# A change to a kernel

A Trainium2 kernel in Tile. Each change is traced through the code before it is run; then its result is given, and at the end why.

## The inputs

From the reference program:

~~~python
D_MODEL = 1024
BATCH = 1
SEQ = 512
DEPTH = 1
CTX_LEN = 256
GRID_W = 64
EPS = 1e-6
MIX_WIDTH = D_MODEL
GLA_WIDTH = MIX_WIDTH // 2
DIFF_WIDTH = MIX_WIDTH - GLA_WIDTH
GLA_HEADS = 4
GLA_DV = GLA_WIDTH // GLA_HEADS
GLA_DK = GLA_DV // 2
GLA_QK = GLA_HEADS * GLA_DK
GLA_GATE_RANK = 16
GLA_GATE_NORM = 16.0
GLA_CHUNK = 64
DIFF_HEADS = 4
DIFF_DV = DIFF_WIDTH // DIFF_HEADS
DIFF_DH = DIFF_DV // 2
ROPE_BASE = 10000.0
ROPE_AXIS_DIM = DIFF_DH // 2
Q_BLOCK = 128
FFN_HIDDEN = ((8 * D_MODEL // 3 + 255) // 256) * 256
IN_SIZES = (GLA_QK, GLA_QK, GLA_WIDTH, GLA_WIDTH, 2 * GLA_GATE_RANK, DIFF_WIDTH, DIFF_WIDTH, DIFF_WIDTH)
W_IN_COLS = sum(IN_SIZES)
CHUNK = 64
D_FF = 2816
A_HEADS = 8
A_HEAD_DIM = 64
A_Q_W = A_HEADS * A_HEAD_DIM
IDX_HEADS = 8
IDX_DIM = 64
TOPK_MAX = 256
B_HEADS = 8
QK_NOPE = 64
QK_ROPE = 32
V_DIM = 64
Q_LORA = 384
KV_LORA = 256
B_V_W = B_HEADS * V_DIM
ROPE_THETA = 10000.0
NUM_BUCKETS = 32
MAX_DISTANCE = 128
IN_COLS = sum(IN_SIZES_2)
def setup_inputs(seed=0):
    out = dict(first_inputs(seed))
    for name, value in second_inputs(seed + 1).items():
        if name != "x":
            out[name + "_2"] = value
    return out
def setup_inputs(seed=0):
    import zlib
    import numpy as np
    out = dict(_drawn_inputs(seed))
    spreads = {}
    factors = {'b_mod': 3.929,
     'norm1_g': 8.0,
     'gla_gate_bias': 8.0,
     'gla_norm_g': 8.0,
     'diff_q_norm_g': 8.0,
     'diff_k_norm_g': 8.0,
     'diff_lambda_q': 8.0,
     'diff_lambda_k': 8.0,
     'diff_norm_g': 36.022,
     'norm2_g': 8.0,
     'b_ada_2': 4.072,
     'g_ffn1_2': 8.0,
     'g_mix_2': 7.828,
     'g_cq_2': 8.0,
     'w_uq_2': 3.414,
     'g_ckv_2': 8.0,
     'w_uk_2': 3.861,
     'rel_bias_2': 20.722,
     'g_ffn2_2': 7.447}
    for name, (base, spread) in spreads.items():
        noise = np.random.default_rng([zlib.crc32(name.encode()), seed]).standard_normal(out[name].shape)
        drawn = base * np.exp(spread * noise) if base else spread * noise
        out[name] = __import__('jax').numpy.asarray(drawn.astype(out[name].dtype))
    for name, factor in factors.items():
        out[name] = (out[name] * factor).astype(out[name].dtype)
    return out
~~~

## The kernel

This version passes the check below. Parts that the changes do not touch are left out, as marked.

~~~python
from contextlib import ExitStack
from itertools import islice
import numpy as np
import concourse.bass as bass
import concourse.tile as tile
from concourse import mybir
from concourse._compat import with_exitstack
F32 = mybir.dt.float32
F32R = mybir.dt.float32r
BF16 = mybir.dt.bfloat16
I32 = mybir.dt.int32
U8 = mybir.dt.uint8
AF = mybir.ActivationFunctionType
ALU = mybir.AluOpType
AX = mybir.AxisListType
NT = 512
NCX = 256
KD = 8
EPS = 1e-6
BIG = 1.0e30
TAKEN = -3.0e38
LEVELS = (64, 32, 16, 8, 4, 2, 1)
GROUPS = ((0, 8), (8, 7), (15, 7))
NHID = 22
NA, NE, ND = 14, 4, 20
PG, PB, PC = 2, 4, 2
def _bucket_steps():
    n_at = list(range(0, 8)) + [8, 12, 16, 23, 32, 46, 64, 91]
    order, steps = [15], [-float(1 << 30)]
    for b in range(14, -1, -1):
        order.append(b)
        steps.append(-(n_at[b + 1] - 1.0))
    for b in range(1, 16):
        order.append(16 + b)
        steps.append(float(n_at[b]))
    return order, steps
# ... lines 37 to 74 left out
_CONST_A = ("ident", "perm", "dmask", "freq", "steps", "q4mask")
def _feat(v):
    v = np.asarray(v)
    v = v.reshape(v.shape[:-1] + (v.shape[-1] // 128, 128))
    return np.moveaxis(v, -1, 0)
def _rows(w, kt):
    w = np.asarray(w)
    m = w.shape[1] // 128
    return np.ascontiguousarray(w.reshape(kt, 128, m, 128).transpose(2, 1, 0, 3)).reshape(m, 128, kt * 128)
def _modw(w):
    w = np.asarray(w)
    n = w.shape[1] // 1024
    return np.ascontiguousarray(w.reshape(8, 128, n, 8, 4, 32).transpose(2, 0, 1, 4, 3, 5)).reshape(n, 8, 128, 1024)
_SMALLS = (
# ... lines 89 to 92 left out
def pack(inp):
# ... lines 94 to 111 left out
    order, _ = _bucket_steps()
# ... lines 113 to 118 left out
    sm["rb"] = np.tile(rb, (4, 1))
    sm["rb_prev"] = np.tile(rp, (4, 1))
# ... lines 121 to 136 left out
    def tokw(v, per):
        kt, n = v.shape[0] // 128, v.shape[1]
        return np.ascontiguousarray(v.reshape(kt // per, per, 128, n).transpose(0, 2, 1, 3)).reshape(kt // per, 128, per * n)
# ... lines 140 to 147 left out
    def ffn(a, b, name):
        t = _rows(a, 8)
        out[name + "_in"] = np.ascontiguousarray(t.reshape(2, NHID, 128, 1024).transpose(1, 2, 0, 3)).reshape(NHID, 128, 2048)
        for i, (k0, n) in enumerate(GROUPS):
            out[f"{name}_out{i}"] = _rows(b[k0 * 128:(k0 + n) * 128], n)
# ... lines 153 to 170 left out
def kernel_body(ctx: ExitStack, tc: tile.TileContext, A: dict, out: bass.AP, dbg=None):
    nc = tc.nc
    V, SC, PE, GP = nc.vector, nc.scalar, nc.tensor, nc.gpsimd
    const = ctx.enter_context(tc.tile_pool(name="const", bufs=1))
    sp = ctx.enter_context(tc.tile_pool(name="s", bufs=1))
    sq_p = ctx.enter_context(tc.tile_pool(name="sq", bufs=5))
    wr = ctx.enter_context(tc.tile_pool(name="wr", bufs=3))
    wh = ctx.enter_context(tc.tile_pool(name="wh", bufs=4))
    wl = ctx.enter_context(tc.tile_pool(name="wl", bufs=4))
    dram = ctx.enter_context(tc.tile_pool(name="dram", bufs=1, space=bass.MemoryType.DRAM))
    tiny = ctx.enter_context(tc.tile_pool(name="tiny", bufs=12))
    ps_p = ctx.enter_context(tc.tile_pool(name="ps", bufs=1, space=bass.MemoryType.PSUM))
    def S(name, dt=F32):
        return sp.tile([128, 1024], dt, tag="a", name=name, bufs=NA)
    def E(name, dt=F32):
        return sp.tile([128, 1024], dt, tag="e", name=name, bufs=NE)
    def D(name, dt=F32):
        return sp.tile([128, 1024], dt, tag="d", name=name, bufs=ND)
    def SQ(name):
        return sq_p.tile([128, 256], F32, tag="sq", name=name)
    def T(name, n=4, dt=F32):
        t = tiny.tile([128, 16], dt, tag="t", name=name)
        return t[:, :n]
    def M(name, n=8):
        t = tiny.tile([128, 16], F32, tag="m", name=name, bufs=8)
        return t[:, :n]
    def G(name="g"):
        return ps_p.tile([128, 512], F32, tag="g", name=name, bufs=PG)
    def B(name="a"):
        return ps_p.tile([128, 512], F32, tag="b", name=name, bufs=PB)
    def C(name="c"):
        return ps_p.tile([128, 512], F32, tag="c", name=name, bufs=PC)
    def see(name, ap):
        if dbg is not None and name in dbg:
            nc.sync.dma_start(out=dbg[name], in_=ap)
    c3 = const.tile([128, 24], F32, name="c3")
    nc.scalar.dma_start(out=c3, in_=A["c3"])
    widths = {"ident": 128, "perm": 128, "dmask": 32, "freq": 16, "steps": 1, "q4mask": 32}
    ca = const.tile([128, sum(widths.values())], F32, name="ca")
# ... lines 210 to 215 left out
    smalls = const.tile([128, sum(w for _, w in _SMALLS)], F32, name="smalls")
# ... lines 217 to 222 left out
    def x_tiles(src, queue):
        xs[:] = [D(f"x{i}") for i in range(4)]
        for i in range(4):
            queue.dma_start(out=xs[i], in_=src[:, 2 * i:2 * i + 2, :])
    def xk(k):
        return xs[k // 2][:, (k % 2) * 512:(k % 2) * 512 + 512]
# ... lines 229 to 232 left out
    ones = const.tile([128, 128], F32, name="ones")
    V.memset(ones, 1.0)
    csil = const.tile([128, 24], F32, name="csil")
    SC.activation(csil, c3, AF.Silu)
    modx = const.tile([128, 48], F32, name="modx")
    modc = const.tile([128, 16], F32, name="modc")
    mod2 = const.tile([128, 72], F32, name="mod2")
    def mod_raw(src):
        raw = wr.tile([128, 1024], F32, tag="raw", name="raw")
        nc.sync.dma_start(out=raw, in_=src)
        return raw
    def mod_close(ps, dst, bias):
        t = SQ("modt")
        q8 = lambda a: a.rearrange("p (q r) -> p q r", r=32)
        V.tensor_tensor(q8(t), q8(ps), cs["dmask"].unsqueeze(1).to_broadcast([128, 8, 32]), op=ALU.mult)
        r = T("modr", 8)
        V.tensor_reduce(r, q8(t), axis=AX.X, op=ALU.add)
        V.tensor_tensor(dst, r, bias, op=ALU.add)
    def mod_mm(p, lhsT, src, first, last):
        for g in range(4):
            PE.matmul(p[32 * g:32 * g + 32, :256], lhsT=lhsT, rhs=src[:, 256 * g:256 * g + 256],
                      start=first, stop=last, tile_position=(0, 32 * g))
    def mod_vec(src, ci, dst, bias, pool=False):
        acc = D("macc")
        for k in range(KD):
# ... lines 258 to 271 left out
    def load_w(src, n):
        raw = wr.tile([128, 1024], F32, tag="raw", name="raw")
        nc.sync.dma_start(out=raw[:, :n], in_=src)
        hi = wh.tile([128, 1024], F32R, tag="hi", name="hi")
        lo = wl.tile([128, 1024], F32R, tag="lo", name="lo")
        SC.copy(hi[:, :n], raw[:, :n])
        V.tensor_tensor(lo[:, :n], raw[:, :n], hi[:, :n].bitcast(F32), op=ALU.subtract)
        return hi, lo
    def mm3(ps, whi, wlo, xh, xl, first, last):
        PE.matmul(ps, lhsT=whi, rhs=xh, start=first, stop=False)
        PE.matmul(ps, lhsT=whi, rhs=xl, start=False, stop=False)
        PE.matmul(ps, lhsT=wlo, rhs=xh, start=False, stop=last)
    def mul(w, kt, ps, f, mc=128):
        hi, lo = w
        for k in range(kt):
            c = slice(k * mc, k * mc + mc)
            xh, xl = f(k)
            mm3(ps, hi[:, c], lo[:, c], xh, xl, k == 0, k == kt - 1)
    def half(f, hf):
        return lambda k: tuple(a[:, hf * 256:hf * 256 + 256] for a in f(k))
    def proj(src, kt, jobs):
        w = load_w(src, kt * 128)
        for ps, f in jobs:
            mul(w, kt, ps, f)
    def proj_halves(srcs, kt, outs, f):
        ws = [load_w(s, kt * 128) for s in srcs]
        for hf in range(2):
            for k in range(kt):
                c = slice(k * 128, k * 128 + 128)
                xh, xl = half(f, hf)(k)
                for (hi, lo), ps in zip(ws, outs):
                    mm3(ps[:, hf * 256:hf * 256 + 256], hi[:, c], lo[:, c], xh, xl, k == 0, k == kt - 1)
    def proj_tok(src, kt, per, n, toks):
        us = [load_w(src[u], per * n) for u in range(kt // per)]
        for f, evac in toks:
            ps = G("ptok")
            for k in range(kt):
                xh, xl = f(k)
                hi, lo = us[k // per]
                c = slice((k % per) * n, (k % per) * n + n)
                PE.matmul(ps[:, :n], lhsT=xh, rhs=hi[:, c], start=k == 0, stop=False)
                PE.matmul(ps[:, :n], lhsT=xh, rhs=lo[:, c], start=False, stop=False)
                PE.matmul(ps[:, :n], lhsT=xl, rhs=hi[:, c], start=False, stop=k == kt - 1)
            evac(ps[:, :n])
            yield
    def emit(*gens):
        for g in gens:
            for _ in g:
                pass
    def chain(*gens):
        for g in gens:
            yield from g
    def step(g, n):
        for _ in islice(g, n):
            pass
    def pipeline(units, fill=None, n=0):
        live, units = [], iter(units)
# ... lines 329 to 340 left out
    def split(dst_hi, dst_lo, src):
        SC.copy(dst_hi, src)
        V.tensor_tensor(dst_lo, src, dst_hi.bitcast(F32), op=ALU.subtract)
    def rsq(v, n):
        y, t = T("rsy", n), T("rst", n)
        V.tensor_scalar(y.bitcast(I32), v.bitcast(I32), -0.5, 1597463007.0, op0=ALU.mult, op1=ALU.add)
        for _ in range(3):
            V.scalar_tensor_tensor(t, y, -0.5, y, op0=ALU.mult, op1=ALU.mult)
            V.tensor_tensor(t, t, v, op=ALU.mult)
            V.scalar_tensor_tensor(y, t, 1.5, y, op0=ALU.add, op1=ALU.mult)
        return y
    def norm_factor(src, name):
        acc = SQ("nacc")
        for k in range(KD):
            if k == 0:
                SC.activation(acc, src(k), AF.Square)
            else:
                sq = SQ("nsq")
                SC.activation(sq, src(k), AF.Square)
                V.tensor_tensor(acc, acc, sq, op=ALU.add)
        ps = B("nps")
        for t in range(2):
            PE.matmul(ps[:, t:t + 1], lhsT=acc[:, t * 128:t * 128 + 128], rhs=ones[:, 0:1], start=True, stop=True)
        v = T("nv", 2)
        V.tensor_scalar(v, ps[:, 0:2], 1.0 / 1024, EPS, op0=ALU.mult, op1=ALU.add)
        y = rsq(v, 2)
        dg = SQ("ndg")
        V.tensor_tensor(dg.rearrange("p (t i) -> p t i", t=2), ident.unsqueeze(1).to_broadcast([128, 2, 128]),
                        y.unsqueeze(2).to_broadcast([128, 2, 128]), op=ALU.mult)
        pr = B("nbc")
        PE.matmul(pr[:, :256], lhsT=ones, rhs=dg, start=True, stop=True)
        return pr[:, :256]
    def modulated(ks, src, r, gs, sh, dst):
        for k in ks:
            t = SQ("mt")
            V.scalar_tensor_tensor(t, src(k), gs[:, k:k + 1], r, op0=ALU.mult, op1=ALU.mult)
            hi, lo = dst(k)
            SC.activation(hi, t, AF.Identity, bias=sh[:, k:k + 1])
            V.scalar_tensor_tensor(lo, t, sh[:, k:k + 1], hi.bitcast(F32), op0=ALU.add, op1=ALU.subtract)
    def gains(g, scale, name):
        t = const.tile([128, 8], F32, name=name)
        V.scalar_tensor_tensor(t, scale, 1.0, g, op0=ALU.add, op1=ALU.mult)
        return t
    def pair(t):
        return t[:, 0:512], t[:, 512:1024]
    def xh_(hf):
        return lambda k: xk(k)[:, hf * 256:hf * 256 + 256]
    def norm_x(g, scale, sh, name):
        h, gs = [], []
        def go(hf):
            if not h:
                gs.append(gains(g, scale, name))
                h.extend(D(f"h{k}", F32R) for k in range(KD))
            r = norm_factor(xh_(hf), f"r{hf}")
            modulated(range(KD), xh_(hf), r, gs[0], sh, half(lambda k: pair(h[k]), hf))
        return (lambda k: pair(h[k])), go
    def add_out(ps, m, gate, hf=None):
        x = xk(m) if hf is None else xh_(hf)(m)
        V.scalar_tensor_tensor(x, ps, gate[:, m:m + 1], x, op0=ALU.mult, op1=ALU.add)
    def out_gemm(srcs, kt, f2, gate, after, halves=False):
        if not halves:
            for m in range(KD):
                if m < 4 or after is None:
                    ps = G("dn")
                    proj(srcs[m], kt, [(ps, f2(None))])
                    add_out(ps, m, gate)
        else:
            for m in range(4):
                w = load_w(srcs[m], kt * 128)
                ps = G("dn")
                for hf in range(2):
                    mul(w, kt, ps[:, hf * 256:hf * 256 + 256], f2(hf))
                add_out(ps, m, gate)
        if after is not None:
            ms = range(4, KD)
            ws = [load_w(srcs[m], kt * 128) for m in ms]
            for hf in range(2):
                for m, w in zip(ms, ws):
                    ps = B("dn")
                    mul(w, kt, ps[:, :256], f2(hf))
                    add_out(ps[:, :256], m, gate, hf)
                after(hf)
    def by_half(f):
        return lambda hf: f if hf is None else half(f, hf)
    background = []
    def bg():
        while background:
            try:
                next(background[0])
                return
            except StopIteration:
                background.pop(0)
    def ffn(name, h, gate, after):
        for gi, (k0, n) in enumerate(GROUPS):
            hid = []
            for i in range(n):
# ... lines 437 to 454 left out
                for _ in range((2 * (i > 2), 3, 2)[gi]):
                    bg()
            out_gemm(A[f"{name}_out{gi}"], n, by_half(lambda k: pair(hid[k])), gate, after if gi == 2 else None)
    gs_c = const.tile([128, 8], F32, name="gs_c")
    gs_1 = const.tile([128, 8], F32, name="gs_1")
    hx = [D(f"hx{k}", F32R) for k in range(KD)]
    hcp = [D(f"hc{k}", F32R) for k in range(4)]
    hx_k = lambda k: pair(hx[k])
    def hc_k(k):
        b = (k % 2) * 512
        return hcp[k // 2][:, b:b + 256], hcp[k // 2][:, b + 256:b + 512]
    ctx_k = lambda k: cT[k // 4][:, (k % 4) * 256:(k % 4) * 256 + 256]
    facs = [norm_factor(ctx_k, "rc")] + [norm_factor(xh_(hf), "rx") for hf in range(2)]
    fsb = []
    for i, f in enumerate(facs):
        t = SQ(f"fac{i}")
        V.tensor_copy(t, f)
        fsb.append(t)
    for hq in range(2):
        pv = [G("modp") for _ in range(2)]
        for k in range(KD):
            raw = mod_raw(A["w_mod0"][hq, k])
            for v in range(2):
                PE.matmul(pv[v][0:2], lhsT=csil[:, k:16:8], rhs=raw[:, v * 512:v * 512 + 512], start=k == 0, stop=k == KD - 1)
        row = S("mrow")
        for v in range(2):
            (SC.copy if v else V.tensor_copy)(row[0:2, v * 512:v * 512 + 512], pv[v][0:2])
        pt = B("mrT")
        for i in range(8):
# ... lines 484 to 493 left out
        for hf in range(2):
# ... lines 495 to 497 left out
    c4 = lambda t: t.rearrange("p (c i) -> p c i", i=128)
# ... lines 499 to 508 left out
    nbias = const.tile([128, 4], F32, name="nbias")
# ... lines 510 to 520 left out
        V.tensor_scalar(t, u, 30.0, None, op0=ALU.min)
# ... lines 522 to 524 left out
        SC.activation(t, t, AF.Ln, bias=1.0)
    for t, u in zip(ga, gu):
        V.tensor_tensor(u, u, t, op=ALU.max)
    cf, eb, cec = S("cf"), S("eb"), S("cec")
    tb = const.tile([128, 8], F32, name="tb")
# ... lines 530 to 537 left out
    V.tensor_tensor(eb, eb, gu[1], op=ALU.subtract)
# ... lines 539 to 543 left out
        ps, pc = G(), G()
# ... lines 545 to 548 left out
        ps = G()
        proj(A["w_fm"][2 + m], KD, [(ps, hx_k)])
        SC.activation(gq[:, m * 512:m * 512 + 512], ps, AF.Copy, scale=0.125)
    def tok_k(t):
        if t < 2:
            return lambda k: tuple(a[:, t * 128:t * 128 + 128] for a in hc_k(k))
        return lambda k: tuple(a[:, (t - 2) * 128:(t - 2) * 128 + 128] for a in hx_k(k))
    def tok_store(dst):
        def put(t):
            return lambda ps: SC.copy(dst[t // 2][:, (t % 2) * 512:(t % 2) * 512 + 512], ps)
        return [(tok_k(t), put(t)) for t in range(6)]
# ... lines 560 to 563 left out
    dec = const.tile([128, 16], F32, name="dec")
    SC.activation(dec[:, 0:8], c4(cf)[:, :, 127], AF.Exp, scale=-1.0 / 16)
    SC.activation(dec[:, 8:16], tb, AF.Exp, scale=-1.0 / 16)
    st = []
    def state(srcs, prev, a, dst):
        kk = S("ktok")
        ps = B("kT")
        i = 0
        for k_ap, _ in srcs:
# ... lines 573 to 576 left out
        ps = B("st")
# ... lines 578 to 608 left out
        V.tensor_tensor(c4(kx[0]), cl_b, c4(cf), op=ALU.subtract)
        SC.activation(kx[0], kx[0], AF.Exp, scale=-1.0 / 16)
        SC.activation(kx[1], eb, AF.Exp, scale=-1.0 / 16)
# ... lines 612 to 621 left out
    lev = const.tile([128, 896], U8, name="lev")
# ... lines 623 to 625 left out
    at = [S(f"at{i}") for i in range(2)]
    def block(e, cp, i):
        j, p = divmod(i, 2)
        ch = 2 * cp + j
        return slice(64 * e, 64 * e + 64), slice(p * 512 + ch * 128, p * 512 + ch * 128 + 128), (p, ch)
# ... lines 631 to 662 left out
    def levels():
        for li, h in enumerate(LEVELS + (0,)):
            level(li, h)
            yield
# ... lines 667 to 669 left out
        SC.activation(qf, cf, AF.Exp, scale=-1.0 / 16)
        V.tensor_tensor(qf, qf, gq, op=ALU.mult)
        V.tensor_tensor(c4(qb), tb_b, c4(eb), op=ALU.subtract)
        SC.activation(qb, qb, AF.Exp, scale=-1.0 / 16)
        V.tensor_tensor(qb, qb, gq, op=ALU.mult)
# ... lines 675 to 694 left out
    dng = const.tile([128, 2], F32, name="dng")
# ... lines 696 to 701 left out
    lam = const.tile([128, 4], F32, name="lam")
# ... lines 703 to 713 left out
    g8 = lambda t: t.rearrange("p (g f) -> p g f", f=64)
    def normed(ps, which, t, scale2, dst_=None):
        n = E("dn_")
        SC.activation(n[:, 512:1024], ps, AF.Square)
        v = T("dv", 8)
        V.tensor_reduce(v, g8(n[:, 512:1024]), axis=AX.X, op=ALU.add)
        V.tensor_scalar(v, v, 1.0 / 64, EPS, op0=ALU.mult, op1=ALU.add)
        y = rsq(v, 8)
        if scale2 != 1.0:
            V.tensor_scalar(y, y, scale2, None, op0=ALU.mult)
        a = n[:, 0:512]
        if t >= 2:
            cosb = rope[:, which * 512 + (t - 2) * 64:which * 512 + (t - 2) * 64 + 64]
            sinb = rope[:, which * 512 + 256 + (t - 2) * 64:which * 512 + 256 + (t - 2) * 64 + 64]
            V.tensor_tensor(g8(a), g8(ps), cosb.unsqueeze(1).to_broadcast([128, 8, 64]), op=ALU.mult)
            for x in range(2):
                dst = n[:, 512:1024].rearrange("p (g x u f) -> p g x u f", x=2, u=2, f=16)
                sv = sinb.rearrange("p (x u f) -> p x u f", x=2, u=2)
                pv = ps.rearrange("p (g x u f) -> p g x u f", x=2, u=2, f=16)
                for u in range(2):
                    V.tensor_tensor(dst[:, :, x, u, :], pv[:, :, x, 1 - u, :],
                                    sv[:, x, u, :].unsqueeze(1).to_broadcast([128, 8, 16]), op=ALU.mult)
            V.tensor_tensor(a, a, n[:, 512:1024], op=ALU.add)
        else:
            V.tensor_tensor(g8(a), g8(ps), gqk[:, 128:192].unsqueeze(1).to_broadcast([128, 8, 64]), op=ALU.mult)
        a2 = a if dst_ is None else dst_
        V.tensor_tensor(g8(a2), g8(a), y.unsqueeze(2).to_broadcast([128, 8, 64]), op=ALU.mult)
        return a2
    def flip(a):
        pt = B("dnT")
        for hd in range(4):
            PE.transpose(pt[:, hd * 128:hd * 128 + 128], a[:, hd * 128:hd * 128 + 128], ident)
        return pt
    rows = lambda c: (slice(64 * c, 64 * c + 64), slice(64 - 64 * c, 128 - 64 * c))
    K2 = [{}, {}]
    def put_k(t):
        def go(ps):
            pt = flip(normed(ps, 1, t, 1.0))
            i = 2 if t < 2 else (t - 2) // 2
            for c in range(2):
                a, b = rows(c)
                if t % 2 == 0:
                    K2[c][i] = D(f"k2{c}{i}", F32R)
                d = K2[c][i].rearrange("p (h k) -> p h k", h=4)[:, :, (t % 2) * 128:(t % 2) * 128 + 128]
                SC.copy(d[a], c4(pt[a]))
                V.tensor_tensor(d[b], c4(pt[a]), d[a].bitcast(F32), op=ALU.subtract)
        return go
    qn_t = lambda qt: qn[qt // 2][:, (qt % 2) * 512:(qt % 2) * 512 + 512]
    def put_q(t):
        def go(ps):
            if t % 2 == 0:
                qn.append(D("qn"))
            normed(ps, 0, t, 0.125, qn_t(t - 2))
        return go
    def stack_q(qt):
        pt = flip(qn_t(qt))
        Q = [S(f"q2{c}", F32R) for c in range(2)]
        for c in range(2):
            a, b = rows(c)
            SC.copy(Q[c][a, 0:512], pt[a])
            SC.copy(Q[c][b, 0:512], pt[a])
            V.tensor_tensor(Q[c][a, 512:1024], pt[a], Q[c][a, 0:512].bitcast(F32), op=ALU.subtract)
            V.tensor_tensor(Q[c][b, 512:1024], pt[a], Q[c][a, 0:512].bitcast(F32), op=ALU.subtract)
        return Q
    dv = [D(f"dv{i}") for i in range(3)]
    dvt = lambda t: dv[t // 2][:, (t % 2) * 512:(t % 2) * 512 + 512]
    qn = []
    gr = []
    def gr_proj():
        gr.extend(S(f"gr{i}") for i in range(2))
        for m in range(4):
            ps = G()
            proj(A["w_fm"][4 + m], KD, [(ps, hx_k)])
            SC.copy(gr[m // 2][:, (m % 2) * 512:(m % 2) * 512 + 512], ps)
            yield
    def mod_1(v, pool=False):
        return mod_vec(A["w_mod"][v], 0, modx[:, 16 + 8 * v:24 + 8 * v], sm["b_mod"][:, 16 + 8 * v:24 + 8 * v], pool)
    mods = chain(*(mod_1(v, True) for v in range(3)))
    fill = chain(proj_tok(A["w_gv"], KD, 2, 512, tok_store(gv)), proj_tok(A["w_dv"], KD, 2, 512, tok_store(dv)))
    for _ in levels():
# ... lines 794 to 797 left out
    for _ in states():
# ... lines 799 to 802 left out
    for _ in outputs():
# ... lines 804 to 806 left out
    def tile_of(ts, q, x):
        if x not in ts[q // 2]:
            ts[q // 2][x] = D("mx", F32R)
        return ts[q // 2][x].rearrange("p (h i) -> p h i", h=4)[:, :, (q % 2) * 128:(q % 2) * 128 + 128]
    Qs, po_, fac_ = {}, {}, {}
    def unit(qt, hd):
        if hd == 0:
            if qt == 0:
                Qs[0] = stack_q(0)
            fac_[qt] = tiny.tile([128, 16], F32, tag="f", name="dfac", bufs=2)
        if hd == 2 and qt < 3:
            Qs[qt + 1] = stack_q(qt + 1)
        Q2, fac = Qs[qt], fac_[qt]
        sx, sc = [B("sx0"), B("sx1")], C("sc")
        for c in range(2):
            for i in range(3):
                d = sx[c][:, i * 256:i * 256 + 256] if i < 2 else sc[:, c * 256:c * 256 + 256]
                for x in range(2):
                    PE.matmul(d, lhsT=Q2[c][:, x * 512 + hd * 128:x * 512 + hd * 128 + 128],
                              rhs=K2[c][i][:, hd * 256:hd * 256 + 256], start=x == 0, stop=x == 1)
        yield
        mx, su = M("mx"), M("su")
        for c in range(2):
            V.tensor_reduce(mx[:, c:c + 1], sx[c], axis=AX.X, op=ALU.max, negate=True)
        V.tensor_reduce(mx[:, 2:4], sc.rearrange("p (c k) -> p c k", c=2), axis=AX.X, op=ALU.max, negate=True)
        V.tensor_tensor(mx[:, 4:6], mx[:, 0:2], mx[:, 2:4], op=ALU.min)
        es = [E("e0"), E("e1")]
        for c in range(2):
            SC.activation(es[c][:, 0:512], sx[c], AF.Exp, bias=mx[:, 4 + c:5 + c], accum_out=su[:, c:c + 1])
            SC.activation(es[c][:, 512:768], sc[:, c * 256:c * 256 + 256], AF.Exp, bias=mx[:, 4 + c:5 + c], accum_out=su[:, 2 + c:3 + c])
        V.tensor_tensor(su[:, 4:6], su[:, 0:2], su[:, 2:4], op=ALU.add)
        V.reciprocal(su[:, 6:8], su[:, 4:6])
# ... lines 839 to 855 left out
        if hd == 0:
            po_[qt] = S("od")
        od = po_[qt]
        SC.copy(od[:, hd * 128:hd * 128 + 128], p1[:, 256:384])
        if hd < 3:
            return
        SC.activation(od[:, 512:1024], od[:, 0:512], AF.Square)
        v = T("dss", 4)
        V.tensor_reduce(v, c4(od[:, 512:1024]), axis=AX.X, op=ALU.add)
        V.tensor_tensor(fac[:, 4:8], fac[:, 0:4], fac[:, 0:4], op=ALU.mult)
        V.tensor_tensor(v, v, fac[:, 4:8], op=ALU.mult)
        V.tensor_scalar(v, v, 1.0 / 128, EPS, op0=ALU.mult, op1=ALU.add)
        y = rsq(v, 4)
        V.tensor_tensor(y, y, fac[:, 0:4], op=ALU.mult)
        V.tensor_tensor(c4(od[:, 0:512]), c4(od[:, 0:512]), y.unsqueeze(2).to_broadcast([128, 4, 128]), op=ALU.mult)
        yield
        yield
        yield
        pt = G("doT")
        for hd in range(4):
            PE.transpose(pt[:, hd * 128:hd * 128 + 128], od[:, hd * 128:hd * 128 + 128], ident)
        SC.activation(tile_of(dmx, qt, 0), c4(pt), AF.Copy, scale=dng[:, 0:1])
        V.scalar_tensor_tensor(tile_of(dmx, qt, 1), c4(pt), dng[:, 0:1], tile_of(dmx, qt, 0).bitcast(F32), op0=ALU.mult, op1=ALU.subtract)
    def merge():
        for t in gr:
            th = S("grt")
            SC.activation(th, t, AF.Tanh, scale=0.5)
            V.scalar_tensor_tensor(t, th, 1.0, t, op0=ALU.add, op1=ALU.mult)
        yield
# ... lines 885 to 897 left out
    def mk(hf):
        def f(k):
            ts = gmx if k < 4 else dmx
            return tuple(ts[hf][x][:, (k % 4) * 256:(k % 4) * 256 + 256] for x in range(2))
        return f
# ... lines 903 to 909 left out
    gt1, gt2, gt3 = (const.tile([128, 8], F32, name=f"hg{i}") for i in range(3))
# ... lines 911 to 915 left out
    spill = dram.tile([128, KD, NT], F32, name="spill")
    for i in range(4):
        nc.scalar.dma_start(out=spill[:, 2 * i:2 * i + 2, :], in_=xs[i])
    def stack(ps, scale, hi_ap, lo_ap):
        SC.activation(hi_ap, ps, AF.Copy, scale=scale)
        V.scalar_tensor_tensor(lo_ap, ps, scale, hi_ap.bitcast(F32), op0=ALU.mult, op1=ALU.subtract)
# ... lines 922 to 930 left out
    ps = G()
# ... lines 932 to 934 left out
    ps = G()
    proj(A["w2"][5], KD, [(ps, h2_k)])
    SC.copy(misc[:, 0:512], ps)
    pt = B("mT")
# ... lines 939 to 942 left out
    wi = const.tile([128, 32], F32, name="wi")
# ... lines 944 to 951 left out
    def select():
        sc2, sc1 = S("score"), S("score")
        score = {1: sc1[:, 0:256], 2: sc1[:, 512:896], 3: sc2[:, 0:512]}
        for qt in range(1, 4):
            nk = 128 * (qt + 1)
            w0 = score[qt]
            for hd in range(8):
                ps = B("ix")
                q_ap = qi[hd // 2][:, (hd % 2) * 384 + (qt - 1) * 128:(hd % 2) * 384 + qt * 128]
                PE.matmul(ps[:, :nk], lhsT=q_ap, rhs=ki[:, 0:nk], start=True, stop=False)
                PE.matmul(ps[:, :nk], lhsT=q_ap, rhs=ki[:, 512:512 + nk], start=False, stop=True)
                t = S("rl")
                SC.activation(t[:, :nk], ps[:, :nk], AF.Relu)
                sw = wi[:, qt * 8 + hd:qt * 8 + hd + 1]
                if hd == 0:
                    V.tensor_scalar(w0, t[:, :nk], sw, None, op0=ALU.mult)
                else:
                    V.scalar_tensor_tensor(w0, t[:, :nk], sw, w0, op0=ALU.mult, op1=ALU.add)
                if hd % 2:
                    yield
            V.memset(w0[0:64, nk - 64:nk], -BIG)
        for qt in range(1, 4):
            nk = 128 * (qt + 1)
            w0 = score[qt]
            for r in range(16):
                m8 = M("m8", 8)
                V.max(m8, w0)
                V.match_replace(w0, m8, w0, TAKEN)
                yield
            V.tensor_scalar(mn(qt)[:, :nk], w0, -2.0e38, -BIG, op0=ALU.is_ge, op1=ALU.mult)
# ... lines 982 to 1005 left out
    hpi = const.tile([128, 1], F32, name="hpi")
    V.memset(hpi, float(np.pi / 2))
    SC.activation(cb, r1, AF.Abs)
    SC.activation(cb, cb, AF.Sin, scale=-1.0, bias=hpi)
# ... lines 1010 to 1019 left out
        pt = B("trT")
# ... lines 1021 to 1024 left out
    see("rot2", rot2)
    def rotate(src, rws, dst):
        ps = B("rt")
        PE.matmul(ps, lhsT=cs["perm"], rhs=src, start=True, stop=True)
        t = S("rtt")
        V.tensor_tensor(t[rws, 0:512], ps[rws], rot2[rws, 512:1024], op=ALU.mult)
        V.tensor_tensor(t[rws, 512:1024], src[rws], rot2[rws, 0:512], op=ALU.mult)
        V.tensor_tensor(dst, t[rws, 0:512], t[rws, 512:1024], op=ALU.add)
    cqn = [[D(f"cq{hf}{x}", F32R) for x in range(2)] for hf in range(2)]
    ckn = [D(f"ck{hf}", F32R) for hf in range(2)]
    def latent(n, g, dst):
        kt = n // 128
        def go(t):
            def put(ps):
                r = S("lat")
                v = T("lss", 1)
                SC.activation(r[:, 512:512 + n], ps, AF.Square, accum_out=v)
                V.tensor_scalar(v, v, 1.0 / n, EPS, op0=ALU.mult, op1=ALU.add)
                y = rsq(v, 1)
                V.scalar_tensor_tensor(r[:, 0:n], ps, y, g, op0=ALU.mult, op1=ALU.mult)
                pt = B("latT")
                for j in range(kt):
                    PE.transpose(pt[:, j * 128:j * 128 + 128], r[:, j * 128:j * 128 + 128], ident)
                hi, lo = (d.rearrange("p (k i) -> p k i", i=256)[:, :, (t % 2) * 128:(t % 2) * 128 + 128] for d in dst(t // 2))
                split(hi, lo, c4(pt[:, :n]))
            return (lambda k: tuple(a[:, t * 128:t * 128 + 128] for a in h2_k(k))), put
        return [go(t) for t in range(4)]
# ... lines 1052 to 1054 left out
    ckv_h = lambda hf: (lambda k: tuple(ckn[hf][:, x * 512 + k * 256:x * 512 + k * 256 + 256] for x in range(2)))
    def lat_proj(src, kt, f2):
        w = load_w(src, kt * 128)
        ps = G("lp")
        for hf in range(2):
            mul(w, kt, ps[:, hf * 256:hf * 256 + 256], f2(hf))
        return ps
    hs = lambda ts, hd: ts[hd // 2][:, (hd % 2) * 512:(hd % 2) * 512 + 512]
    vb, qh, kh = [], [], []
    def latents():
        yield from proj_tok(A["w_ckv"], KD, 4, 256, latent(256, g_lat[:, 384:640], lambda hf: pair(ckn[hf])))
        yield from proj_tok(A["w_cq"], KD, 2, 384, latent(384, g_lat[:, 0:384], lambda hf: [cqn[hf][x][:, 0:768] for x in range(2)]))
        vb.extend(D(f"vb{i}") for i in range(2))
        yield from proj_tok(A["w_uv"], 2, 2, 512, [
            (lambda k, t=t: tuple(a[:, (t % 2) * 128:(t % 2) * 128 + 128] for a in ckv_h(t // 2)(k)),
             lambda ps, t=t: SC.copy(vb[t // 2][:, (t % 2) * 512:(t % 2) * 512 + 512], ps)) for t in range(4)])
        qh.extend(S(f"qh{i}") for i in range(4))
        kh.extend(D(f"kh{i}") for i in range(4))
        kp = S("kp")
        rotate(misc[:, 0:512], slice(64, 96), kp[64:96, 0:512])
        for hd in range(8):
            GP.tensor_copy(hs(kh, hd)[64:96], kp[64:96, 0:512])
        yield
        for m in range(2):
            ps = lat_proj(A["w_uq"][m], 3, cq_h)
            t = S("qpe")
            SC.copy(t[:, 0:512], ps)
            yield
            rotate(t[:, 0:512], slice(0, 128), t[:, 512:1024])
            for i in range(4):
                SC.copy(hs(qh, 4 * m + i)[64:96], t[32 * i:32 * i + 32, 512:1024])
        for m in range(4):
            ps = lat_proj(A["w_uk"][m], 2, ckv_h)
            for e in range(2):
                SC.copy(hs(kh, 2 * m + e)[0:64], ps[64 * e:64 * e + 64])
            ps = lat_proj(A["w_uq"][2 + m], 3, cq_h)
            for e in range(2):
                SC.copy(hs(qh, 2 * m + e)[0:64], ps[64 * e:64 * e + 64])
            yield
    pick = select()
    for i, _ in enumerate(latents()):
        step(pick, 2)
    crow = const.tile([128, 192], BF16, name="crow")
    t = SQ("chunk")
    nc.scalar.dma_start(out=t[:, 0:192], in_=A["const_chunk"])
    V.tensor_copy(crow, t[:, 0:192])
    ob = [D(f"ob{i}", F32R) for i in range(4)]
    ls = 96.0 ** -0.5
    def softmax(ps, scale, e):
        mx = M("mx")
        V.tensor_reduce(mx[:, 0:1], ps, axis=AX.X, op=ALU.max, negate=True)
        if scale != 1.0:
            V.tensor_scalar(mx[:, 0:1], mx[:, 0:1], scale, None, op0=ALU.mult)
        SC.activation(e, ps, AF.Exp, scale=scale, bias=mx[:, 0:1], accum_out=mx[:, 2:3])
        V.reciprocal(mx[:, 3:4], mx[:, 2:3])
        V.tensor_scalar(e, e, mx[:, 3:4], None, op0=ALU.mult)
    bo = {}
    def unit_b(hp, qt):
        nk = 128 * (qt + 1)
        ps = [B("bs") for _ in range(2)]
        for e_ in range(2):
            hd = 2 * hp + e_
            PE.matmul(ps[e_][:, :nk], lhsT=hs(qh, hd)[0:96, qt * 128:qt * 128 + 128], rhs=hs(kh, hd)[0:96, :nk],
                      start=True, stop=False)
            PE.matmul(ps[e_][:, nk - 64:nk], lhsT=crow[:, 0:128], rhs=crow[:, 128:192], start=False, stop=True)
        yield
        es = [E("be") for _ in range(2)]
        for e_ in range(2):
            softmax(ps[e_][:, :nk], ls, es[e_][:, :nk])
        yield
        for e in es:
            pt = C("bT")
            for j in range(qt + 1):
                PE.transpose(pt[:, j * 128:j * 128 + 128], e[:, j * 128:j * 128 + 128], ident)
            SC.copy(e[:, 512:512 + nk], pt[:, :nk])
        yield
        if qt == 0:
            bo[hp] = G("bo")
        po = bo[hp]
        for j in range(qt + 1):
            for e_ in range(2):
                hd = 2 * hp + e_
                PE.matmul(po[64 * e_:64 * e_ + 64, qt * 128:qt * 128 + 128],
                          lhsT=vb[j // 2][:, (j % 2) * 512 + hd * 64:(j % 2) * 512 + hd * 64 + 64],
                          rhs=es[e_][:, 512 + j * 128:640 + j * 128], start=j == 0, stop=j == qt,
                          tile_position=(0, 64 * e_))
        if qt == 3:
            split(ob[hp][:, 0:512], ob[hp][:, 512:1024], po)
# ... lines 1143 to 1157 left out
        ps = G()
# ... lines 1159 to 1171 left out
    first = const.tile([128, 2], F32, name="first")
# ... lines 1173 to 1181 left out
    dl = const.tile([128, 8], F32, name="dl")
    V.tensor_tensor(dl, sm["rb"], sm["rb_prev"], op=ALU.subtract)
    co = const.tile([128, 3, 32], BF16, name="co")
# ... lines 1185 to 1194 left out
    def unit_a(qt, g0):
        nk = 128 * (qt + 1)
        nf = max(nk, 256)
        ps = [B("as") for _ in range(2)]
        for x_ in range(2):
# ... lines 1200 to 1204 left out
            stp = S("stp", F32).bitcast(BF16)
            st = lambda s_: stp[:, s_ * 512:s_ * 512 + nk]
            for s_ in range(4):
                gi = qt * 32 + g * 4 + s_
                V.tensor_scalar(st(s_), pj[:, :nk], thr[:, gi:gi + 1], None, op0=ALU.is_ge)
            for i in range(3):
                for s_ in range(4):
                    PE.matmul(ps[x_][32 * s_:32 * s_ + 32, :nk], lhsT=co[:, i, :], rhs=st(s_), start=False, stop=i == 2,
                              tile_position=(0, 32 * s_))
        yield
        es = [E("ae") for _ in range(2)]
        for x_ in range(2):
            softmax(ps[x_][:, :nk], 1.0, es[x_][:, :nk])
        yield
        for e in es:
            pt = C("aT")
            for j in range(qt + 1):
                PE.transpose(pt[:, j * 128:j * 128 + 128], e[:, j * 128:j * 128 + 128], ident)
            SC.copy(e[:, 512:512 + nk], pt[:, :nk])
        yield
        if g0 == 0:
            ao[qt] = G("ao")
        po = ao[qt]
        for j in range(qt + 1):
            for x_ in range(2):
                PE.matmul(po[64 * x_:64 * x_ + 64, g0 * 128:g0 * 128 + 128], lhsT=mtok(j, 0, 64),
                          rhs=es[x_][:, 512 + j * 128:640 + j * 128], start=j == 0, stop=j == qt,
# ... lines 1232 to 1243 left out
    def gates():
        for m in range(KD):
            sigs[m] = D("sig")
            for z in range(2):
                ps = G("gl")
                proj(A["w2"][11 + 8 * z + m], KD, [(ps, h2_k)])
                SC.activation(sigs[m][:, z * 512:z * 512 + 512], ps, AF.Tanh, scale=0.5)
                yield
    gate = gates()
# ... lines 1253 to 1263 left out
        for hf in range(2):
# ... lines 1265 to 1274 left out
    def final(hf):
        r = norm_factor(xh_(hf), "rf")
        for k in range(KD):
            t = SQ("yo")
            V.scalar_tensor_tensor(t, xh_(hf)(k), sm["g_final"][:, k:k + 1], r, op0=ALU.mult, op1=ALU.mult)
            nc.sync.dma_start(out=out[k][:, hf * 256:hf * 256 + 256], in_=t)
    ffn("f2", h, gt3, final)
def kernel(**inputs):
    import concourse.bacc as bacc
    from concourse.bass_utils import run_bass_kernel_spmd
    arrays = {f"in_{k}_dram": v for k, v in pack(inputs).items()}
    nc = bacc.Bacc("TRN2", target_bir_lowering=False, num_devices=1)
    aps = {k[3:-5]: nc.dram_tensor(k, v.shape, mybir.dt.from_np(v.dtype), kind="ExternalInput").ap() for k, v in arrays.items()}
    out = nc.dram_tensor("out_0_dram", (KD, 128, NT), F32, kind="ExternalOutput").ap()
    with tile.TileContext(nc) as tc:
        kernel_body(tc, aps, out)
    r = run_bass_kernel_spmd(nc, [arrays], core_ids=[0])
    y = r.results[0]["out_0_dram"]
    return np.ascontiguousarray(y.reshape(1, KD * 128, NT).transpose(0, 2, 1))
~~~

## The check

Each version is built for the chip and then run in the instruction-level simulator with its race detector on. The run must end, and the outputs must be finite and agree with the reference within bounds. A version can fail by a data race, a semaphore race, a deadlock, NaN or inf, wrong values, a read of memory that it has not written, or a refusal by the build. The simulator fills memory that was never written with NaN and refuses most reads of bytes that still belong to an earlier tile. Tile gives a tile its slot at its first write; tiles of one tag take their slots in the order in which the code first writes them, while other ready work may be reordered; a deadlock over slots is found when the kernel is built.

## Change 1, to the kernel above

~~~diff
--- before.py
+++ after.py
@@ -358,7 +358,7 @@
                 sq = SQ("nsq")
                 SC.activation(sq, src(k), AF.Square)
                 V.tensor_tensor(acc, acc, sq, op=ALU.add)
-        ps = B("nps")
+        ps = C("nps")
         for t in range(2):
             PE.matmul(ps[:, t:t + 1], lhsT=acc[:, t * 128:t * 128 + 128], rhs=ones[:, 0:1], start=True, stop=True)
         v = T("nv", 2)
@@ -367,7 +367,7 @@
         dg = SQ("ndg")
         V.tensor_tensor(dg.rearrange("p (t i) -> p t i", t=2), ident.unsqueeze(1).to_broadcast([128, 2, 128]),
                         y.unsqueeze(2).to_broadcast([128, 2, 128]), op=ALU.mult)
-        pr = B("nbc")
+        pr = C("nbc")
         PE.matmul(pr[:, :256], lhsT=ones, rhs=dg, start=True, stop=True)
         return pr[:, :256]
     def modulated(ks, src, r, gs, sh, dst):
@@ -405,12 +405,13 @@
                     proj(srcs[m], kt, [(ps, f2(None))])
                     add_out(ps, m, gate)
         else:
+            ws = [load_w(srcs[m], kt * 128) for m in range(4)]
+            pss = [B("dn") for _ in range(4)]
+            for hf in range(2):
+                for m in range(4):
+                    mul(ws[m], kt, pss[m][:, hf * 256:hf * 256 + 256], f2(hf))
             for m in range(4):
-                w = load_w(srcs[m], kt * 128)
-                ps = G("dn")
-                for hf in range(2):
-                    mul(w, kt, ps[:, hf * 256:hf * 256 + 256], f2(hf))
-                add_out(ps, m, gate)
+                add_out(pss[m], m, gate)
         if after is not None:
             ms = range(4, KD)
             ws = [load_w(srcs[m], kt * 128) for m in ms]
@@ -726,18 +727,17 @@
             cosb = rope[:, which * 512 + (t - 2) * 64:which * 512 + (t - 2) * 64 + 64]
             sinb = rope[:, which * 512 + 256 + (t - 2) * 64:which * 512 + 256 + (t - 2) * 64 + 64]
             V.tensor_tensor(g8(a), g8(ps), cosb.unsqueeze(1).to_broadcast([128, 8, 64]), op=ALU.mult)
-            for x in range(2):
-                dst = n[:, 512:1024].rearrange("p (g x u f) -> p g x u f", x=2, u=2, f=16)
-                sv = sinb.rearrange("p (x u f) -> p x u f", x=2, u=2)
-                pv = ps.rearrange("p (g x u f) -> p g x u f", x=2, u=2, f=16)
-                for u in range(2):
-                    V.tensor_tensor(dst[:, :, x, u, :], pv[:, :, x, 1 - u, :],
-                                    sv[:, x, u, :].unsqueeze(1).to_broadcast([128, 8, 16]), op=ALU.mult)
-            V.tensor_tensor(a, a, n[:, 512:1024], op=ALU.add)
+            dst = n[:, 512:1024].rearrange("p (g x u f) -> p g x u f", x=2, u=2, f=16)
+            sv = sinb.rearrange("p (x u f) -> p x u f", x=2, u=2)
+            pv = ps.rearrange("p (g x u f) -> p g x u f", x=2, u=2, f=16)
+            for u in range(2):
+                V.tensor_tensor(dst[:, :, :, u, :], pv[:, :, :, 1 - u, :],
+                                sv[:, :, u, :].unsqueeze(1).to_broadcast([128, 8, 2, 16]), op=ALU.mult)
+            GP.tensor_tensor(a, a, n[:, 512:1024], op=ALU.add)
         else:
             V.tensor_tensor(g8(a), g8(ps), gqk[:, 128:192].unsqueeze(1).to_broadcast([128, 8, 64]), op=ALU.mult)
         a2 = a if dst_ is None else dst_
-        V.tensor_tensor(g8(a2), g8(a), y.unsqueeze(2).to_broadcast([128, 8, 64]), op=ALU.mult)
+        GP.tensor_tensor(g8(a2), g8(a), y.unsqueeze(2).to_broadcast([128, 8, 64]), op=ALU.mult)
         return a2
     def flip(a):
         pt = B("dnT")
@@ -773,7 +773,6 @@
             SC.copy(Q[c][a, 0:512], pt[a])
             SC.copy(Q[c][b, 0:512], pt[a])
             V.tensor_tensor(Q[c][a, 512:1024], pt[a], Q[c][a, 0:512].bitcast(F32), op=ALU.subtract)
-            V.tensor_tensor(Q[c][b, 512:1024], pt[a], Q[c][a, 0:512].bitcast(F32), op=ALU.subtract)
         return Q
     dv = [D(f"dv{i}") for i in range(3)]
     dvt = lambda t: dv[t // 2][:, (t % 2) * 512:(t % 2) * 512 + 512]
@@ -821,9 +820,9 @@
         for c in range(2):
             for i in range(3):
                 d = sx[c][:, i * 256:i * 256 + 256] if i < 2 else sc[:, c * 256:c * 256 + 256]
-                for x in range(2):
-                    PE.matmul(d, lhsT=Q2[c][:, x * 512 + hd * 128:x * 512 + hd * 128 + 128],
-                              rhs=K2[c][i][:, hd * 256:hd * 256 + 256], start=x == 0, stop=x == 1)
+                for x, r in enumerate((slice(0, 128), rows(c)[0])):
+                    PE.matmul(d, lhsT=Q2[c][r, x * 512 + hd * 128:x * 512 + hd * 128 + 128],
+                              rhs=K2[c][i][r, hd * 256:hd * 256 + 256], start=x == 0, stop=x == 1)
         yield
         mx, su = M("mx"), M("su")
         for c in range(2):
@@ -867,7 +866,7 @@
         V.tensor_scalar(v, v, 1.0 / 128, EPS, op0=ALU.mult, op1=ALU.add)
         y = rsq(v, 4)
         V.tensor_tensor(y, y, fac[:, 0:4], op=ALU.mult)
-        V.tensor_tensor(c4(od[:, 0:512]), c4(od[:, 0:512]), y.unsqueeze(2).to_broadcast([128, 4, 128]), op=ALU.mult)
+        GP.tensor_tensor(c4(od[:, 0:512]), c4(od[:, 0:512]), y.unsqueeze(2).to_broadcast([128, 4, 128]), op=ALU.mult)
         yield
         yield
         yield
@@ -1061,6 +1060,7 @@
         return ps
     hs = lambda ts, hd: ts[hd // 2][:, (hd % 2) * 512:(hd % 2) * 512 + 512]
     vb, qh, kh = [], [], []
+    ls = 96.0 ** -0.5
     def latents():
         yield from proj_tok(A["w_ckv"], KD, 4, 256, latent(256, g_lat[:, 384:640], lambda hf: pair(ckn[hf])))
         yield from proj_tok(A["w_cq"], KD, 2, 384, latent(384, g_lat[:, 0:384], lambda hf: [cqn[hf][x][:, 0:768] for x in range(2)]))
@@ -1082,14 +1082,14 @@
             yield
             rotate(t[:, 0:512], slice(0, 128), t[:, 512:1024])
             for i in range(4):
-                SC.copy(hs(qh, 4 * m + i)[64:96], t[32 * i:32 * i + 32, 512:1024])
+                SC.activation(hs(qh, 4 * m + i)[64:96], t[32 * i:32 * i + 32, 512:1024], AF.Copy, scale=ls)
         for m in range(4):
             ps = lat_proj(A["w_uk"][m], 2, ckv_h)
             for e in range(2):
                 SC.copy(hs(kh, 2 * m + e)[0:64], ps[64 * e:64 * e + 64])
             ps = lat_proj(A["w_uq"][2 + m], 3, cq_h)
             for e in range(2):
-                SC.copy(hs(qh, 2 * m + e)[0:64], ps[64 * e:64 * e + 64])
+                SC.activation(hs(qh, 2 * m + e)[0:64], ps[64 * e:64 * e + 64], AF.Copy, scale=ls)
             yield
     pick = select()
     for i, _ in enumerate(latents()):
@@ -1099,15 +1099,12 @@
     nc.scalar.dma_start(out=t[:, 0:192], in_=A["const_chunk"])
     V.tensor_copy(crow, t[:, 0:192])
     ob = [D(f"ob{i}", F32R) for i in range(4)]
-    ls = 96.0 ** -0.5
-    def softmax(ps, scale, e):
+    def softmax(ps, e):
         mx = M("mx")
         V.tensor_reduce(mx[:, 0:1], ps, axis=AX.X, op=ALU.max, negate=True)
-        if scale != 1.0:
-            V.tensor_scalar(mx[:, 0:1], mx[:, 0:1], scale, None, op0=ALU.mult)
-        SC.activation(e, ps, AF.Exp, scale=scale, bias=mx[:, 0:1], accum_out=mx[:, 2:3])
+        SC.activation(e, ps, AF.Exp, bias=mx[:, 0:1], accum_out=mx[:, 2:3])
         V.reciprocal(mx[:, 3:4], mx[:, 2:3])
-        V.tensor_scalar(e, e, mx[:, 3:4], None, op0=ALU.mult)
+        GP.tensor_tensor(e, e, mx[:, 3:4].to_broadcast([128, e.shape[1]]), op=ALU.mult)
     bo = {}
     def unit_b(hp, qt):
         nk = 128 * (qt + 1)
@@ -1120,7 +1117,7 @@
         yield
         es = [E("be") for _ in range(2)]
         for e_ in range(2):
-            softmax(ps[e_][:, :nk], ls, es[e_][:, :nk])
+            softmax(ps[e_][:, :nk], es[e_][:, :nk])
         yield
         for e in es:
             pt = C("bT")
@@ -1214,7 +1211,7 @@
         yield
         es = [E("ae") for _ in range(2)]
         for x_ in range(2):
-            softmax(ps[x_][:, :nk], 1.0, es[x_][:, :nk])
+            softmax(ps[x_][:, :nk], es[x_][:, :nk])
         yield
         for e in es:
             pt = C("aT")
~~~

### Trace

1. Hunks in order.
 a. `norm_factor`: `ps` and `pr` move from `B` (tag "b", `PB` = 4 banks) to `C` (tag "c", `PC` = 2 banks).
 b. `out_gemm`, halves branch: four `load_w` up front, four `B("dn")` banks, half-outer loop, then four `add_out`.
 c. `normed`: rope product loop merged over `x`; the add and the final scaling go to `GP`; tag "e" tile `n`.
 d. `stack_q`: the write of `Q[c][b, 512:1024]` is removed.
 e. `unit`: the x = 1 matmul uses partitions `rows(c)[0]` only.
 f. `unit`: the last `od` scaling goes to `GP`.
 g. `latents`: `ls` is defined earlier; both `qh` writes are scaled by `ls`.
 h. `softmax` loses `scale`; its last multiply goes to `GP` with a broadcast; both callers are updated.

2. Hunk a, one call. The PSUM tiles first written are `nps` (two one-column matmuls) and then `nbc` (`PE.matmul(pr[:, :256], lhsT=ones, rhs=dg, ...)`). `nps` is last read by `V.tensor_scalar(v, ps[:, 0:2], ...)`. `nbc` is returned, so its bank is held until the caller has read it. Most callers read at once: `final` and `norm_x` consume `r` in the loop that follows. With two banks, one call needs at most both, so those sites need no third bank.

3. Hunk a, the other caller: `facs = [norm_factor(ctx_k, "rc")] + [norm_factor(xh_(hf), "rx") for hf in range(2)]`. `norm_factor` has no `yield`, so three calls are traced in full before the loop with `V.tensor_copy(t, f)`. The order of first writes on tag "c" is nps0, nbc0, nps1, nbc1, nps2, nbc2. By hand with two banks:
 - nps0 and nbc0 are written; nps0 is released once v0 is computed. nbc0 holds one bank.
 - nps1 takes the other bank and is released after v1.
 - nbc1 takes that bank. Now nbc0 and nbc1 hold both banks.
 - nps2 needs a third bank. One comes free only after `V.tensor_copy(t, f)` for fac0 or fac1.
 With tag "b" there were four: nbc0, nbc1 and two more, so nps2 and nbc2 had room.

4. Question: can the copy to fac0 be moved ahead of the third call, since other ready work may be reordered? Its source nbc0 is ready. Its destination is `SQ(f"fac{i}")`, tag "sq", five slots, and its first write is this copy. The first writes on tag "sq" in code order are: nacc0, seven nsq, ndg0; nacc1, seven nsq, ndg1; nacc2, seven nsq, ndg2; then fac0, fac1, fac2. Tiles of one tag are first written in that order, so fac0 cannot be written before ndg2. ndg2 is written from `y`, which is `rsq(v, 2)`, which needs v2, which reads nps2. The chain closes on itself: nps2 waits for the bank of nbc0 or nbc1; that bank waits for the copy into fac0 or fac1; the copies wait for ndg2; ndg2 waits for nps2. A free choice between the two banks does not help, because both are held by tiles whose only reader is a fac copy. The order rule leaves no schedule that gets out of it.

5. Could unprinted lines change that? The three calls, the loop and both allocators are all printed, and no line between the `facs` assignment and the copy loop is left out. The cycle needs nothing unseen.

6. Hunk b. Tags "hi" and "lo" have 4 slots each, and `ws` holds exactly four; "raw" has 3 and each is released after its subtract. Four `B` banks equal `PB`, and all are released by the four `add_out` calls. Within a bank, half 0 finishes its whole group (k = 0 to kt - 1) before half 1 starts with `start`; the Trainium skill's PSUM page says that a start clears written bits over the bank, not data, so the finished half keeps its values. For their "hi" and "lo" slots the next four `load_w` wait only for matmuls already issued earlier in program order. No fault appears here.

7. Hunk c. `dst[:, :, :, u, :]` has shape [128, 8, 2, 16], and so does `pv`; `sv[:, :, u, :].unsqueeze(1)` broadcasts to the same. For u = 0 and x = 1 the write covers offsets g·64 + 32 to 47 and reads g·64 + 48 to 63, as the old loop did. The PSUM operand `pv` stays on the Vector engine. Both `GP` operations read `n` and `y` and write `n` or the `qn` tile, all in SBUF; the skill forbids GpSimd only PSUM operands. Tile makes the cross-engine waits.

8. Hunks d and e. Does anything still read the unwritten low half of `Q`? The x = 0 pass reads columns 0 to 511 on all partitions, both halves written by `SC.copy`. The x = 1 pass reads columns 512 and up on `rows(c)[0]`: partitions 0 to 63 for c = 0, 64 to 127 for c = 1, exactly the rows that the kept subtract writes. On those rows `K2` holds the high part, so the sum is qh·kh + qh·kl + ql·kh; only ql·kl is lost, which is of second order in the rounding residue. The half-height matmuls for c = 0 and c = 1 into the shared `sc` bank are separated by full-height ones, and the start partitions 0 and 64 are legal row positions.

9. Hunk f reads `od` and `y`, both SBUF. Hunk g: rows 0 to 63 and 64 to 95 of every `qh` head get the factor `ls` once, and `kh` gets none, so the product equals the old scaled score. The `crow` term is now added unscaled; its values are left out (`const_chunk`, built in `pack`), so its size is not judged. Hunk h: row maxima are then of already scaled scores, so no multiply by `scale` is owed; `mx[:, 3:4].to_broadcast` matches the shape of `e` and lies in SBUF.

10. Weighing. One fault is found, in hunk a: three `norm_factor` results alive at once on a two-bank tag, with their release locked behind the "sq" order. It occurs near the start of the kernel and on every schedule, and a deadlock over slots is found when the kernel is built, before any value can be computed. The unscaled chunk mask is only a possible fault and would be met later. The forecast is a deadlock, with nps2 of the third call waiting for a "c" bank.

Verdict before the run: it deadlocks (chance of passing: 4 in 100).

### Result

The version deadlocked.

~~~text
DeadlockException: Deadlock detected!
Tile nps_231 (needed by I-232, InstMatmult from kernel.py::363) is waiting for a slot of tag 'c' of pool 'ps' (bufs=2); all of that tag's slots are held by nbc_162, nbc_206.
Tile hi_731 (needed by I-733, InstTensorCopy from kernel.py::277) is waiting for a slot of tag 'hi' (without tag= or offset=, a tile's tag is its name) of pool 'wh' (bufs=4); all of that tag's slots are held by hi_459, hi_584, hi_642, hi_699.
Tile raw_839 (needed by I-840, InstDMACopy from kernel.py::274) is waiting for a slot of tag 'raw' (without tag= or offset=, a tile's tag is its name) of pool 'wr' (bufs=3); all of that tag's slots are held by raw_729, raw_827, raw_833.
If the tiles on a line above must be live at the same time, raise bufs= for their tag or give some of them another tag.
  line 1286, in kernel: with tile.TileContext(nc) as tc:
~~~

## Trying a fix

Steps 3 and 4 found this fault. The message shows their cycle: nps_231, written by the matmul at line 363, waits for a slot of tag 'c' (bufs=2) held by nbc_162 and nbc_206, the first two factors. The waits on hi_731 and raw_839 are not separate causes. One cure is to copy each factor before the next call.

~~~diff
--- before.py
+++ after.py
@@ -466,5 +466,5 @@
         return hcp[k // 2][:, b:b + 256], hcp[k // 2][:, b + 256:b + 512]
     ctx_k = lambda k: cT[k // 4][:, (k % 4) * 256:(k % 4) * 256 + 256]
-    facs = [norm_factor(ctx_k, "rc")] + [norm_factor(xh_(hf), "rx") for hf in range(2)]
+    facs = (norm_factor(src, name) for src, name in ((ctx_k, "rc"), (xh_(0), "rx"), (xh_(1), "rx")))
     fsb = []
     for i, f in enumerate(facs):
~~~

The generator puts each fac copy before the next nacc in the "sq" order, so nbc0 and nbc1 can leave their "c" banks without ndg2. In the third call fac0, fac1, nacc2 and one nsq or ndg2 need at most four of five "sq" slots. After the loop three copies stay live, as before. The remaining risk is a later fault hidden by the build stop, chiefly the unscaled crow term or the four-bank out_gemm branch; a pass is likely. Chance of passing: 84 in 100.

The patched version failed with a data race.

~~~text
PsumBankConflict: PSUM bank conflict (core 0): PE WRITE(sc_2526) and the earlier PE WRITE(sc_2526) both use PSUM bank 0, partitions 0-31, and nothing orders them: the earlier instruction is PE instruction #1148 and engine PE is only synchronized with PE instructions through #1147. PSUM collision: two Tensor Engine matmuls from different row tiles (stationary operands at SBUF partitions 0 and 64, tiling mode 64x128) write the same PSUM bank quadrant (partitions 0-127 and 0-127) without ordering. The PE array runs different row tiles of one tiling mode concurrently; on trn2 this is NRT error 1004 (PSUM_COLLISION) at 4 or more fp32 columns per matmul and silently wrong sums at 1-2 columns. Order the two with a semaphore wait, or put them on different banks. (neuron-cc's scheduler fences such pairs, in a pass concourse does not run; Tile serializes the accesses to each PSUM bank.)
[cut]
~~~

### A second try, on top of the first

The first fault is gone: the build now ends, and a fault that the deadlock hid shows. The message, cut after its main part, names two matmuls into sc_2526 from SBUF partitions 0 and 64 in mode 64x128, with PE instruction #1148 not ordered before the later one. In unit, both c write the bank sc at i = 2; hunk e made their x = 1 operands rows(c)[0], so partitions 0 and 64. Step 8's ground, that full-height matmuls lie between, is not accepted as ordering. A repair must put both half-height passes on one row tile; a second sc bank would strain PC = 2. Putting the high rows of K2[1] and the low part of Q[1] on partitions 0 to 63 does this and keeps the shortened pass. The full pass still pairs high Q with both parts of K2.

~~~diff
--- before.py
+++ after.py
@@ -757,5 +757,7 @@
                 d = K2[c][i].rearrange("p (h k) -> p h k", h=4)[:, :, (t % 2) * 128:(t % 2) * 128 + 128]
                 SC.copy(d[a], c4(pt[a]))
-                V.tensor_tensor(d[b], c4(pt[a]), d[a].bitcast(F32), op=ALU.subtract)
+                if c:
+                    SC.copy(d[b], c4(pt[a]))
+                V.tensor_tensor(d[64:128], c4(pt[a]), d[a].bitcast(F32), op=ALU.subtract)
         return go
     qn_t = lambda qt: qn[qt // 2][:, (qt % 2) * 512:(qt % 2) * 512 + 512]
@@ -773,5 +775,5 @@
             SC.copy(Q[c][a, 0:512], pt[a])
             SC.copy(Q[c][b, 0:512], pt[a])
-            V.tensor_tensor(Q[c][a, 512:1024], pt[a], Q[c][a, 0:512].bitcast(F32), op=ALU.subtract)
+            V.tensor_tensor(Q[c][0:64, 512:1024], pt[a], Q[c][a, 0:512].bitcast(F32), op=ALU.subtract)
         return Q
     dv = [D(f"dv{i}") for i in range(3)]
@@ -821,5 +823,5 @@
             for i in range(3):
                 d = sx[c][:, i * 256:i * 256 + 256] if i < 2 else sc[:, c * 256:c * 256 + 256]
-                for x, r in enumerate((slice(0, 128), rows(c)[0])):
+                for x, r in enumerate((slice(0, 128), slice(0, 64))):
                     PE.matmul(d, lhsT=Q2[c][r, x * 512 + hd * 128:x * 512 + hd * 128 + 128],
                               rhs=K2[c][i][r, hd * 256:hd * 256 + 256], start=x == 0, stop=x == 1)
~~~

Every half-height matmul of unit now starts at partition 0, so no two row tiles meet in sc. For c = 1 the low part of K2 overwrites its high copy in place on rows 64 to 127, after rows 0 to 63 hold the high part. Each subtraction has both inputs on the same partitions, and no tile or bank is added. The added copy brings little risk; the unscaled crow term and unseen uses of K2 remain, so a pass is likely. Chance of passing: 85 in 100.

The patched version passed the check.

The pass confirms both repairs for the check; the patched version was not run on a chip. The patch cures both faults. It adds a Scalar copy for c = 1. The first try's "The message shows their cycle" goes too far: the message prints the "c" wait and its holders, while the "sq" order comes from the stated rule. The second try's "A repair must put both half-height passes on one row tile" is too strict: the message also offers a semaphore wait between the two matmuls, or different banks. Hunks b, c, f, g and h were not tested alone.

## Why change 1 failed

Two rules decide the case. A result kept across later allocations of its tag needs a slot for each live tile, and tiles of one tag are first written in code order, as the check states. Before the change, four banks protected the list: two held factors, and two remained for the third call, whose `nps` is read before its `nbc` is written.

The rule behind the second fault came to light only once the build ended. Matmuls from different row tiles of one tiling mode may not write the same PSUM bank and quadrant without an order between them. The message states it, and the Trainium skill's PSUM page agrees. Tile gives two TensorE accesses to one bank within one tile, with no other engine's access to it between them, queue order only, which does not suffice across row tiles. Before hunk e, both passes of the score matmuls in `unit` used all 128 partitions, so no two row tiles met in `sc` there.

The last patch keeps the shortened pass and puts its operands for both values of `c` on one row tile.

On a chip. The build stops while the instructions are being ordered, so no program exists and nothing reaches a chip.

The trace in hindsight. The forecast of a deadlock was right. Steps 3 and 4 decided it, and they hold. The order of "sq" writes in step 4 is shown by the stated rule alone.

Step 8 missed the second fault. It took legal row positions and full-height matmuls in between as enough to separate two row tiles in `sc`; the second run refused that pair. Step 10 therefore counted one fault where there were two.

One slip: step 7 says "Both `GP` operations read `n` and `y`"; the add reads only `n`, and `y` enters with the scaling alone. Nothing rested on it.

Step 9 rested on left-out `const_chunk` values and said so. The patched version still adds the chunk mask unscaled and passes, so within the check's bounds that doubt is settled.

To carry over. When a helper's PSUM tile moves to a tag with fewer banks, count the results its callers keep alive at once, and check whether the copies that release them can run before the next allocation, given the write order of the destination's own tag. When a matmul is cut to fewer partitions, check which row tiles of one tiling mode then write the same PSUM bank and quadrant: queue order does not separate two of them, and the check does not take full-height matmuls between them as an order.
